# A change to a kernel

A Trainium2 kernel in raw Bass. Each change is traced through the code before it is run; then its result is given, and at the end why.

## The inputs

From the reference program:

~~~python
D_MODEL = 1024
BATCH = 1
SEQ = 256
DEPTH = 2
DEC_BATCH = 8
DEC_SEQ = 8
PAST_LEN = 2048
PAGE_SIZE = 128
D_RNN = D_MODEL
N_RNN_HEADS = 16
RNN_BLOCK = D_RNN // N_RNN_HEADS
RG_CONV_W = 4
RG_C = 8.0
D_CONV = D_MODEL
CC_CONV_W = 31
D_FF = 2816
N_EXPERTS = 8
TOP_K = 2
D_FF_EXPERT = 1408
N_DENSE = (DEPTH + 1) // 2
N_MOE = DEPTH // 2
D_IN = 2 * D_RNN + 2 * D_CONV + 2 * D_MODEL
EPS = 1e-6
kernel_name = "hybrid_rglru_conformer_adaln_moe_step"
_drawn_inputs = setup_inputs
def setup_inputs(seed: int = 0) -> dict:
    key = jax.random.key(seed)
    ks = iter(jax.random.split(key, 48))
    nrm = lambda shape, s: jax.random.normal(next(ks), shape, jnp.float32) * s
    D = D_MODEL
    u = jax.random.uniform(next(ks), (DEPTH, D_RNN), jnp.float32, 0.9, 0.999)
    a0 = u ** (1.0 / RG_C)
    rg_lambda = jnp.log(a0) - jnp.log1p(-a0)
    return {
        "x_prompt": nrm((BATCH, SEQ, D), 1.0),
        "x_sample": nrm((DEC_BATCH, DEC_SEQ, D), 1.0),
        "c_prompt": nrm((BATCH, D), 1.0),
        "c_sample": nrm((DEC_BATCH, D), 1.0),
        "state_rglru_h": nrm((DEPTH, DEC_BATCH, D_RNN), 0.5),
        "state_rglru_conv": nrm((DEPTH, DEC_BATCH, RG_CONV_W - 1, D_RNN), 1.0),
        "state_cconv": nrm((DEPTH, DEC_BATCH, CC_CONV_W - 1, D_CONV), 0.5),
        "ada_w": nrm((DEPTH, D, 6 * D), 0.5 * D ** -0.5),
        "ada_b": nrm((DEPTH, 6 * D), 0.02),
        "norm1_g": 1.0 + nrm((DEPTH, D), 0.02),
        "norm2_g": 1.0 + nrm((DEPTH, D), 0.02),
        "w_in": nrm((DEPTH, D, D_IN), D ** -0.5),
        "rg_conv_w": nrm((DEPTH, RG_CONV_W, D_RNN), RG_CONV_W ** -0.5),
        "rg_conv_b": nrm((DEPTH, D_RNN), 0.02),
        "rg_wa": nrm((DEPTH, N_RNN_HEADS, RNN_BLOCK, RNN_BLOCK), RNN_BLOCK ** -0.5),
        "rg_ba": nrm((DEPTH, D_RNN), 0.02),
        "rg_wx": nrm((DEPTH, N_RNN_HEADS, RNN_BLOCK, RNN_BLOCK), RNN_BLOCK ** -0.5),
        "rg_bx": nrm((DEPTH, D_RNN), 0.02),
        "rg_lambda": rg_lambda,
        "w_branch_a": nrm((DEPTH, D_RNN, D), D_RNN ** -0.5),
        "cc_dw_w": nrm((DEPTH, CC_CONV_W, D_CONV), CC_CONV_W ** -0.5),
        "cc_dw_b": nrm((DEPTH, D_CONV), 0.02),
        "cc_ln_g": 1.0 + nrm((DEPTH, D_CONV), 0.02),
        "cc_ln_b": nrm((DEPTH, D_CONV), 0.02),
        "w_branch_b": nrm((DEPTH, D_CONV, D), D_CONV ** -0.5),
        "b_branch_b": nrm((DEPTH, D), 0.02),
        "w_out": nrm((DEPTH, D, D), D ** -0.5),
        "ffn_w_gate": nrm((N_DENSE, D, D_FF), D ** -0.5),
        "ffn_w_up": nrm((N_DENSE, D, D_FF), D ** -0.5),
        "ffn_w_down": nrm((N_DENSE, D_FF, D), D_FF ** -0.5),
        "moe_router_w": nrm((N_MOE, D, N_EXPERTS), D ** -0.5),
        "moe_router_b": nrm((N_MOE, N_EXPERTS), 0.01),
        "moe_w_gate": nrm((N_MOE, N_EXPERTS, D, D_FF_EXPERT), D ** -0.5),
        "moe_w_up": nrm((N_MOE, N_EXPERTS, D, D_FF_EXPERT), D ** -0.5),
        "moe_w_down": nrm((N_MOE, N_EXPERTS, D_FF_EXPERT, D), D_FF_EXPERT ** -0.5),
        "final_norm_g": 1.0 + nrm((D,), 0.02),
    }
def setup_inputs(seed=0):
    import zlib
    import numpy as np
    out = dict(_drawn_inputs(seed))
    spreads = {}
    factors = {'rg_ba': 8.0, 'rg_bx': 3.862, 'final_norm_g': 2.953}
    for name, (base, spread) in spreads.items():
        noise = np.random.default_rng([zlib.crc32(name.encode()), seed]).standard_normal(out[name].shape)
        drawn = base * np.exp(spread * noise) if base else spread * noise
        out[name] = __import__('jax').numpy.asarray(drawn.astype(out[name].dtype))
    for name, factor in factors.items():
        out[name] = (out[name] * factor).astype(out[name].dtype)
    return out
~~~

## The kernel

This version passes the check below. Parts that the changes do not touch are left out, as marked.

~~~python
from contextlib import ExitStack
from functools import partial
import concourse.bass as bass
from concourse import mybir
F32 = mybir.dt.float32
F32R = mybir.dt.float32r
BF16 = mybir.dt.bfloat16
I32 = mybir.dt.int32
ALU = mybir.AluOpType
ACT = mybir.ActivationFunctionType
AX = mybir.AxisListType
P = 128
DEPTH = 2
D = 1024
NT = D // P
TP = 256
NB, TS = 8, 8
T = TP + NB * TS
NSEQ = 1 + NB
# ... lines 20 to 24 left out
NE = 8
FE = 1408
# ... lines 27 to 34 left out
NSLICE = 12
GG, XR, GA, GB, YR, BA, BB, WO = 0, 16, 24, 32, 40, 48, 56, 64
GU, DN = C_LAYER[0] + PER_LAYER, C_LAYER[0] + PER_LAYER + 2 * NF
# ... lines 38 to 54 left out
GW, DW = FE // 4, D // 4
CAP, NG, GS = 96, 3, 32
NBLK = 14
NLAST, NGL = 3, 2
NGRP = NLAST * NGL + NBLK * NG
HEAD = (("big", 0), ("small", 0), ("big", 1), ("big", 2), ("small", 1), ("big", 3))
BIGS = sum(kind == "big" for kind, _ in HEAD)
WIDTH = {"big": NG, "small": NGL}
HEAD_G = [sum(WIDTH[kind] for kind, _ in HEAD[:n]) for n in range(len(HEAD) + 1)]
HEAD_SRC = [i * NGL if kind == "small" else NLAST * NGL + i * NG for kind, i in HEAD]
OFF_N, OFF_G = len(HEAD) - BIGS, HEAD_G[-1] - NG * BIGS
assert NE - NLAST > BIGS and HEAD[0] == ("big", 0) and HEAD[-1][0] == "big"
TT = (128, 128, 64)
_COL = {}
# ... lines 69 to 73 left out
        _COL[_name, _l] = _n
        _n += _w
for _name, _w in (("fg", NT), ("c", NT * NSEQ), ("wr", NT * NE), ("br", NE)):
    _COL[_name] = _n
    _n += _w
NCOL = _n
# ... lines 80 to 86 left out
LT = T // 4
S_AT = 400
N_BANK = (6, 6, 4, 4, 4)
MEAN_BANK, VAR_BANK = 4, 6
def build(nc, stream, ada, moe, cols_d, cst_d, wrg_d, x_d, rc_d, cc_d, y_o, h_o, rc_o, cc_o):
    with ExitStack() as ctx:
        def sem(name):
            return ctx.enter_context(nc.semaphore(name))
        at = [16512]
        def place(name, shape, dt, offset=None):
            size = 2 if dt == BF16 else 4
            for n in shape[1:]:
                size *= n
            if offset is None:
                offset = at[0]
                at[0] += (size + 31) // 32 * 32
            return nc.alloc_sbuf_tensor_at(name, shape, dt, offset=offset)
        x = place("x", [P, NT, T], F32)
        cols = place("cols", [P, NCOL], F32)
        cst = place("cst", [P, NCST], F32)
        ones = place("ones", [P, P], F32)
# ... lines 108 to 110 left out
        csil = place("csil", [P, NT, 32], F32)
# ... lines 112 to 122 left out
        nbi = place("nbi", [P, 2], I32)
        pick2 = place("pick2", [P, 2 * NSEQ], F32)
        ebi = place("ebi", [P, NBLK + NLAST], I32)
        o_xn = at[0]
# ... lines 127 to 171 left out
        o_e = o_arena + 2 * NT * FE * 4
        o_s = o_ring + 4 * NFE * DW * 4
        hn = place("hn", [P, NT, T], F32, o_xn)
        acc = place("acc", [P, NT, T], F32, o_xn)
        route = place("route", [P, 2560], F32, o_xn + 10240)
        gsil = place("gsil", [P, NG, GW], F32, o_xn + 10240)
        hT = place("hT", [P, NG, NFE, GS], F32, o_xn + 10240 + 4224)
        assert o_xn + 10240 + 2 * 4224 <= o_tmp
        hn_tok = place("hn_tok", [P, 3, D], F32, o_tmp)
        assert o_tmp + 3 * D * 4 <= o_ring
        xg = place("xg", [P, NG, NT, GS], F32, o_s)
        slotid = place("slotid", [P, NGRP], F32, o_s + 3072)
        blk96 = place("blk96", [P, NBLK], F32, o_e + 5120 + 3840 + 704)
# ... lines 185 to 191 stand in the diff
        row = place("row", [P, 4, T], F32, o_e)
        wt = place("wt", [P, NG, T], F32, o_e + 5120)
        assert o_e + 5120 + 3840 <= 229344 and o_e >= o_v
        picked = place("picked", [P, NG, DW], F32, o_tmp)
        rows_d = nc.dram_tensor("token_rows", (T * 4, DW), F32, kind="Internal").ap()
        y = place("y", [P, NG, DW], F32, o_csil)
        ps = [ctx.enter_context(nc.psum_tensor(f"ps{i}", [P, 512], F32)) for i in range(8)]
        def col(name, l, i):
            n = _COL[name, l] if l is not None else _COL[name]
            return cols[:, bass.ds(n + i, 1)]
        def cv(name, l, w):
            n = _COL[name, l] if l is not None else _COL[name]
            return cols[:, n:n + w]
        def ct(name, w):
            return cst[:, _CST[name]:_CST[name] + w]
        ident = ct("ident", P)
# ... lines 208 to 228 left out
        ada_rows = sem("ada_rows")
# ... lines 230 to 241 left out
        hn_ready = sem("hn_ready")
# ... lines 243 to 272 left out
        acc_zero = sem("acc_zero")
        m_done = sem("m_done")
        r_pe = sem("r_pe")
        r_dve = sem("r_dve")
        routed = sem("routed")
# ... lines 278 to 280 left out
        now_ready = sem("now_ready")
# ... lines 282 to 285 left out
        hT_ready = sem("hT_ready")
        y_ready = sem("y_ready")
        wt_ready = sem("wt_ready")
        sc_done = sem("sc_done")
        acc_done = sem("acc_done")
# ... lines 291 to 296 stand in the diff
            prompt = buf[:, i, off:off + TP]
            s = buf[:, i, p0:p0 + NB * w].rearrange("p (b t) -> p b t", b=NB)[:, :, off:off + TS]
            return prompt, s
        def samples(ap):
# ... lines 301 to 303 left out
        def bc_t(ap):
            return ap.unsqueeze(2).broadcast_to([P, NB, TS])
# ... lines 306 to 338 left out
            else:
                e.wait_ge(h_made, (p - GU) // 2 + 1)
        STORES = 16 * 3
        PIECES = NT // 2 + 1
# ... lines 343 to 351 stand in the diff
            e.dma_start(cols[:], cols_d).then_inc(x_in, 16)
            e.dma_start(cst[:], cst_d).then_inc(x_in, 16)
            e.dma_start(x[:], x_d).then_inc(x_in, 16)
            for s in range(NA):
# ... lines 356 to 367 left out
            e.wait_ge(ada_rows, NA)
# ... lines 369 to 373 left out
            for g in range(NSLICE - NA - 2):
                s = g + (NA + 2)
                e.wait_ge(ada_rows, ADA0_AFTER[s])
# ... lines 377 to 392 left out
            e.dma_start(adas[1][0][:], ada[NSLICE]).then_inc(ada_landed[0], 16)
# ... lines 394 to 398 left out
            e.dma_start(adas[1][1][:], ada[NSLICE + 1]).then_inc(ada_landed[1], 16)
            for g in range(5):
                for h in range(2):
                    load(GU + 4 + 8 * g + 4 * h, GU + 8 + 8 * g + 4 * h)
                    e.wait_ge(ada_rows, g * 2 + (NSLICE + h + 1))
                    e.dma_start(adas[1][h][:], ada[g * 2 + (NSLICE + h + 2)]).then_inc(ada_landed[h], 16)
            c1 = C_LAYER[1]
            load(DN, DN + 8)
            e.wait_ge(ada_rows, 2 * NSLICE)
# ... lines 408 to 435 left out
            def fetch(at_, done):
                ex = e.value_load(ebi[0:1, at_], min_val=0, max_val=NE - 1)
# ... lines 438 to 443 left out
            for n in range(1, len(HEAD)):
                kind, i = HEAD[n]
                at_ = i if kind == "big" else NBLK + i
                past, made = WIDTH[HEAD[n - 1][0]], 3 * HEAD_G[n]
                fetch(slice(at_, at_ + 1), (made - 2 * past, made - past, made))
            nbig = e.value_load(nbi[0:1, 0:1], min_val=NE - NLAST, max_val=NBLK)
# ... lines 450 to 457 left out
        def _(e):
            e.memset(ones[:], 1.0).then_inc(const_ready, 1)
            e.memset(eps[:], EPS).then_inc(const_ready, 1)
            e.memset(csil[:], 0.0).then_inc(const_ready, 1)
# ... lines 462 to 505 left out
            e.wait_ge(ada_rows, NA)
# ... lines 507 to 510 left out
            c1 = C_LAYER[1]
            e.wait_ge(chunk_done, c1)
            pads()
            e.wait_ge(norm_ready, 3 * NT)
# ... lines 515 to 532 stand in the diff
                pick(b + OFF_N, NG)
            pick(nbig + OFF_N, NG)
        @block.tensor
        def _(e):
# ... lines 537 to 542 left out
            def main(a, b, xs, ready=None):
                for c in range(a, b):
# ... lines 545 to 547 left out
                    for k in range(NT):
                        if ready is not None and c == a:
                            e.wait_ge(*ready(k))
                        mm = split_mm(ps[s][:, 0:T], wtile(s, k), (xs[0][:, k, :], xs[1][:, k, :]),
                                      k == 0, k == NT - 1)
                    mm.then_inc(chunk_done, 1)
            def first(c, n):
# ... lines 555 to 557 left out
                for k in range(NT):
                    e.wait_ge(hn_ready, NT * n + k + 1)
# ... lines 560 to 562 left out
                for k in range(NT):
                    mm = e.matmul(ps[s][:, TP:T], raw[:, s, k * P:(k + 1) * P], bb[:, k, TP:T], start=k == 0,
                                  stop=k == NT - 1)
                mm.then_inc(chunk_done, 1)
            def plain(a, b, buf, ready=None):
                for c in range(a, b):
# ... lines 569 to 571 left out
                    for k in range(NT):
                        if c == a and ready is not None:
                            e.wait_ge(*ready(k))
                        mm = e.matmul(ps[s][:, 0:T], raw[:, s, k * P:(k + 1) * P], buf[:, k, :], start=k == 0,
                                      stop=k == NT - 1)
                    mm.then_inc(chunk_done, 1)
# ... lines 578 to 587 left out
            def rows(slot, s, n_landed, mk):
                e.wait_ge(ada_landed[slot], n_landed)
                e.wait_ge(row_copied, s + 1)
                for k in range(NT // 2):
                    for q in range(4):
                        kk, h = q // 2 * (NT // 2) + k, q % 2
                        mm = e.matmul(ps[5][32 * q:32 * q + 32, 0:256], csil[:, kk, :], mk[:, kk, 256 * h:256 * (h + 1)],
                                      start=k == 0, stop=k == NT // 2 - 1)
                mm.then_inc(ada_rows, 1)
            def turn(s):
                e.wait_ge(row_copied, s + 2)
                e.wait_ge(mod_copied, s + 1)
                for j in range(2):
                    mm = e.matmul(ps[4][:, T + 2 * NSEQ * j:T + 2 * NSEQ * (j + 1)], modrow[:, j * P:(j + 1) * P],
                                  pick2[:], start=True, stop=True)
                mm.then_inc(ada_turned, 1)
            def stat(buf, waits, bank):
                for i in range(NT):
                    if i in waits:
                        e.wait_ge(*waits[i])
                    for j in range(4):
                        mm = e.matmul(ps[bank][32 * j:32 * j + 32, S_AT:S_AT + LT], ones[:, 0:32],
# ... lines 610 to 626 left out
            for l in range(DEPTH):
# ... lines 628 to 631 left out
                if l == 0:
# ... lines 633 to 644 left out
                    for c in range(28, GB):
                        main(b + c, b + c + 1, xs)
                        e.wait_ge(mod_copied, NSLICE)
                        e.wait_ge(row_copied, NSLICE + 1)
# ... lines 649 to 653 left out
                    e.wait_ge(row_copied, NSLICE + 1)
                    e.wait_ge(mod_copied, NSLICE + 1)
# ... lines 656 to 682 left out
                if l == 0:
# ... lines 684 to 694 left out
                    turn(2 * NSLICE - 1)
                    e.wait_ge(evac_done, EV_MIX + EV_GU)
                    e.wait_ge(mod_copied, 2 * NSLICE + 1)
                    e.wait_ge(h_made, NF)
                    for k in range(NF - 4):
                        split_ready(e, DN + k)
                        for m in range(NT):
                            mm = split_mm(ps[m][:, 0:T], wtile((DN + k) % RING, m), (h_hi[:, k, :], h_lo[:, k, :]),
                                          k == 0, False)
                        mm.then_inc(chunk_done, 1)
                    for m in range(NT):
                        for k in range(NF - 4, NF):
                            if m == 0:
                                split_ready(e, DN + k)
                            mm = split_mm(ps[m][:, 0:T], wtile((DN + k) % RING, m), (h_hi[:, k, :], h_lo[:, k, :]),
                                          False, k == NF - 1)
                            if m == NT - 1:
# ... lines 712 to 756 stand in the diff
                for g in range(groups):
                    for j in range(4):
                        mm = e.matmul(ps[4 + j][:, 0:T], y[32 * j:32 * j + 32, g, h * P:(h + 1) * P],
                                      wt[32 * j:32 * j + 32, g, :], start=g == 0, stop=g == groups - 1)
                        if g == groups - 1:
                            mm.then_inc(sc_done, 1)
            def product(buf, g):
                for k in range(NT):
                    for j in range(4):
                        mm = e.matmul(ps[g][32 * j:32 * j + 32, 0:GW], xg[:, g, k, :], buf[:, j, k, :],
                                      start=k == 0, stop=k == NT - 1)
                mm.then_inc(m_done, 1)
            def expert(n, before, groups, past):
                e.wait_ge(g_landed, n * 64 + 64)
                for g in range(groups):
                    if past:
                        e.wait_ge(y_ready, before + (min(g + 1, past) - past))
                    elif g == 2:
                        e.wait_ge(rows_ready, 1)
                    e.wait_ge(xs_ready, before + (g + 1))
                    product(gbuf, g)
                    if past and g == 0:
                        e.wait_ge(y_ready, before)
# ... lines 780 to 782 left out
                for g in range(groups):
                    e.wait_ge(gsil_ready, before + (g + 1))
# ... lines 785 to 788 left out
                for g in range(groups):
                    e.wait_ge(hT_ready, before + (g + 1))
                    for f in range(NFE):
                        for j in range(4):
                            mm = e.matmul(ps[g][32 * j:32 * j + 32, 0:DW], hT[:, g, f, :], dbuf[:, j, f, :],
                                          start=f == 0, stop=f == NFE - 1)
                    mm.then_inc(m_done, 1)
# ... lines 796 to 801 left out
            e.wait_ge(y_ready, nbig * 3 + (OFF_G + NGL))
# ... lines 803 to 808 left out
        def _(e):
            links = [0]
            def link(ins):
                links[0] += 1
                ins.then_inc(act_c, 1)
                e.wait_ge(act_c, links[0])
            def high(c):
# ... lines 816 to 821 left out
                e.activation(whi[:, s, :], raw[:, s, :], ACT.Copy).then_inc(hi_ready, 1)
# ... lines 823 to 881 left out
            for l in range(DEPTH):
# ... lines 883 to 930 left out
                for j in range(4):
                    for i in (2 * j, 2 * j + 1):
                        e.activation(th[:, i, :], ab[:, i, :], ACT.Tanh, scale=sp8[:, l, i:i + 1])
                        ins = e.activation(ab[:, i, :], ab[:, i, :], ACT.Exp, scale=sp8[:, l, i:i + 1])
# ... lines 935 to 950 left out
                for p in range(4):
                    e.wait_ge(prod_summed, 2 * NT * l + 4 * (p + 1))
                    for i in (2 * p, 2 * p + 1):
                        ins = e.activation(v[:, i, TP:T], v[:, i, TP:T], ACT.Identity, bias=col("ccb", l, i))
                    ins.then_inc(v_pair, 1)
                e.wait_ge(q_ready, 2 * l + 2)
                load_sqrt()
                for h in range(2):
                    e.wait_ge(q_ready, 2 * l + h + 1)
                    e.activation(q_hi[:, 4 * h:4 * h + 4, :], gy[:, 4 * h:4 * h + 4, :], ACT.Copy).then_inc(q_high, 1)
# ... lines 961 to 991 left out
                if l == 0:
                    ada_copy(NSLICE)
                    for c in range(GU, DN):
# ... lines 995 to 1001 left out
                        if j == 1:
                            mod_copy(1, NSLICE + g)
                        if j == 3 and g < 11:
                            ada_copy(NSLICE + 1 + g)
                    mod_copy(1, 2 * NSLICE - 1)
                    for c in range(DN + RING, DN + NF):
                        high(c)
# ... lines 1009 to 1025 stand in the diff
                e.activation(row[:, 2 * h:2 * h + 2, 0:TP], ps[3 + 4 * h][:].rearrange("p (n t) -> p n t", n=2),
                             ACT.Copy).then_inc(rows_ready, 1)
            def expert(n, before, made, groups, past):
                for g in range(groups):
                    e.wait_ge(m_done, made + (g + 1))
                    if past:
                        e.wait_ge(hT_ready, before + (min(g + 1, past) - past))
                    e.activation(gsil[:, g, :], ps[g][:, 0:GW], ACT.Silu).then_inc(gsil_ready, 1)
                if past:
                    e.wait_ge(sc_done, n * 8)
                for g in range(groups):
                    e.wait_ge(m_done, made + (2 * groups + g + 1))
                    e.activation(y[:, g, :], ps[g][:, 0:DW], ACT.Copy).then_inc(y_ready, 1)
            for n, (kind, _) in enumerate(HEAD):
                expert(n, HEAD_G[n], 3 * HEAD_G[n], WIDTH[kind], WIDTH[HEAD[n - 1][0]] if n else 0)
            with e.Fori(BIGS, nbig) as b:
                expert(b + OFF_N, b * 3 + OFF_G, b * 9 + 3 * OFF_G, NG, NG)
            expert(nbig + OFF_N, nbig * 3 + OFF_G, nbig * 9 + 3 * OFF_G, NGL, NG)
            e.wait_ge(wt_ready, nbig + (OFF_N + 1))
# ... lines 1045 to 1047 left out
        def _(e):
            links = [0]
            def link(ins):
                links[0] += 1
                ins.then_inc(dve_c, 1)
                e.wait_ge(dve_c, links[0])
# ... lines 1054 to 1107 left out
            def tap(out, src, w, b, k, acc, lag):
                if k == 0:
                    if conv_n[0]:
                        e.wait_ge(conv_step, conv_n[0] - (min(lag, 2) - 1))
                    ins = e.tensor_scalar(acc, src, w, b, ALU.mult, ALU.add)
# ... lines 1113 to 1192 left out
            for l in range(DEPTH):
# ... lines 1194 to 1306 left out
                if l == 0:
# ... lines 1308 to 1314 left out
                        link(e.tensor_tensor(hf, ps[(c + 1) % RING][:, 0:T], hf, ALU.mult))
                        link(e.tensor_copy(h_hi[:, f, :], hf))
                        low(1, h_lo[:, f, :], h_hi[:, f, :], hf).then_inc(h_made, 1)
                        chunk_low(c + 1 + RING)
# ... lines 1319 to 1324 stand in the diff
                        else:
                            e.wait_ge(chunk_done, DN + NF)
                        residual(l, 40, i, ps[i][:, 0:T], x_upd)
# ... lines 1328 to 1341 stand in the diff
            link(e.tensor_reduce(lane[:, 0:1], R(R_REL, P), AX.X, ALU.add))
            link(e.tensor_tensor(lane[:, 4:5], lane[:, 0:1], pm, ALU.subtract))
            link(e.tensor_scalar(lane[:, 4:5], lane[:, 4:5], 1.0 / GS, None, ALU.mult))
            link(e.tensor_scalar(lane[:, 0:1], lane[:, 0:1], 4.0, None, ALU.mult))
            for t in (1, 2):
# ... lines 1347 to 1451 stand in the diff
            e.sem_inc(routed, 1)
# ... lines 1453 to 1464 stand in the diff
                    e.transpose(xg[:, g, :, :].rearrange("p k s -> p (k s)"), picked[:, g, :]).then_inc(xs_ready, 1)
            def follow(seen, at_, groups):
                e.wait_ge(xs_ready, seen)
                e.tensor_copy(now[:, 0:groups], source[:, bass.ds(at_, groups)]).then_inc(now_ready, 1)
            tokens(48, NG)
# ... lines 1470 to 1474 left out
            def weights(at_, groups, step):
                for g, part in enumerate((std, rstd, mean)[:groups]):
                    number = slotid[:, bass.ds(at_ + g, 1)]
                    e.scalar_tensor_tensor(out=wt[:, g, :], in0=row[:, 0, :], scalar=number, in1=row[:, 2, :],
                                           op0=ALU.is_equal, op1=ALU.mult).then_inc(moe_step, 1)
                    e.scalar_tensor_tensor(out=part[:], in0=row[:, 1, :], scalar=number, in1=row[:, 3, :],
                                           op0=ALU.is_equal, op1=ALU.mult).then_inc(moe_step, 1)
                e.wait_ge(moe_step, step + 2 * groups)
                for g, part in enumerate((std, rstd, mean)[:groups]):
                    ins = e.tensor_tensor(wt[:, g, :], wt[:, g, :], part[:], ALU.add)
                ins.then_inc(wt_ready, 1)
            def turned(g):
                for j in range(4):
                    for r in range(4):
# ... lines 1489 to 1491 left out
                        ins = e.transpose(hT[32 * q:32 * q + 32, g, f:f + n, :], blocks_)
                ins.then_inc(hT_ready, 1)
            def hidden(groups, made, done):
                for g in range(groups):
                    e.wait_ge(m_done, made + (groups + g + 1))
# ... lines 1497 to 1567 left out
    cols = np.concatenate(pk, 1)
    f = np.arange(P)
    sel = np.zeros((P, NSEQ), np.float32)
# ... lines 1571 to 1588 left out
    ins = [nc.dram_tensor("in_" + k, v.shape, F32, kind="ExternalInput").ap() for k, v in arrays.items()]
# ... lines 1590 to 1599 left out
~~~

## The check

Each version is built for the chip and then run in the instruction-level simulator with its race detector on. The run must end, and the outputs must be finite and agree with the reference within bounds. A version can fail by a data race, a semaphore race, a deadlock, NaN or inf, wrong values, a read of memory that it has not written, or a refusal by the build. The simulator fills memory that was never written with NaN and refuses most reads of bytes that still belong to an earlier tile.

## Change 1, to the kernel above

~~~diff
--- before.py
+++ after.py
@@ -185,7 +185,10 @@
         source = place("source", [P, NGRP + NG], I32, o_s + 3072 + 256)
         now = place("now", [P, NG], I32, o_s + 3072 + 224)
         lane = place("lane", [P, 8], F32, o_s + 3072 + 192)
-        iota32 = place("iota32", [P, P], F32, o_e + 5120 + 3840)
+        selb = place("selb", [P, 24], BF16, o_xn + 10240 + 2368 * 4)
+        trib = place("trib", [P, P], BF16, o_xn + 10240 + 2384 * 4)
+        oneb = place("oneb", [P, P], BF16, o_xn + 10240 + 2448 * 4)
+        offi = place("offi", [P, 6], I32, o_xn + 10240 + 2520 * 4)
         segs = place("segs", [P, NGRP], F32, o_e + 5120 + 3840 + 512)
         assert o_e + 5120 + 3840 + 704 + 64 <= 229344
         assert o_s + 3072 + 512 <= o_arena
@@ -291,6 +294,7 @@
         x_final = sem("x_final")
         y_out = sem("y_out")
         r_act = sem("r_act")
+        wr_wide = sem("wr_wide")
         def seg(buf, i, hist, off):
             w = hist + TS
             p0 = hist + TP
@@ -343,9 +347,9 @@
         CONVS = NT * (KC + 2 * KR)
         R_SEL, R_P, R_T, R_W, R_C, R_N, R_BASE = 0, 24, 48, 64, 88, 112, 144
         R_A, R_B = 160, 352
-        R_REL, R_M, R_V = 560, 720, 768
-        R_D, R_IN, R_X, R_HIT = 800, 1088, 1376, 1664
-        R_S = 2440
+        R_REL, R_E, R_V = 560, 720, 768
+        R_IN, R_HIT, R_PART, R_TIE, R_THR, R_CAPS, R_ONE = 1088, 1664, 1856, 2240, 2304, 2328, 2360
+        R_S = 2512
         block = ctx.enter_context(nc.Block())
         @block.sync
         def _(e):
@@ -515,18 +519,18 @@
             low(c1 + 4, c1 + 10)
             mixer(1, 10)
             e.wait_ge(m_ready, 2 * NT)
-            e.wait_ge(r_pe, 2)
+            e.wait_ge(r_pe, 4)
             e.memset(acc[:], 0.0).then_inc(acc_zero, 1)
-            def pick(n, groups):
+            def pick(n, groups, lines=now):
                 e.wait_ge(now_ready, n + 1)
                 e.sem_inc(now_seen, 1)
                 for g in range(groups):
                     e.indirect_dma_start(out=picked[:, g, :], out_offset=None, in_=rows_d[:, :],
-                                         in_offset=bass.IndirectOffsetOnAxis(ap=now[:, g:g + 1], axis=0)
+                                         in_offset=bass.IndirectOffsetOnAxis(ap=lines[:, g:g + 1], axis=0)
                                          ).then_inc(picked_landed, 16)
             e.wait_ge(rows_out, 48)
             for n, (kind, _) in enumerate(HEAD):
-                pick(n, WIDTH[kind])
+                pick(n, WIDTH[kind], now if n else source[:, HEAD_SRC[0]:HEAD_SRC[0] + NG])
             e.wait_ge(routed, 1)
             nbig = e.value_load(nbi[0:1, 0:1], min_val=NE - NLAST, max_val=NBLK)
             with e.Fori(BIGS, nbig) as b:
@@ -712,45 +716,56 @@
                                 mm.then_inc(chunk_done, 1)
                             elif k == NF - 1:
                                 mm.then_inc(down_done, 1)
-            e.wait_ge(hn_ready, 4 * NT)
+            e.wait_ge(wr_wide, 1)
             e.wait_ge(hs_ready, 4)
-            for t, m in enumerate(TT):
-                for k in range(NT):
-                    n = _COL["wr"] + k * NE
-                    mm = e.matmul(ps[0][0:m, t * NE:(t + 1) * NE], hn[:, k, t * P:t * P + m],
-                                  cols[:, n:n + NE], start=k == 0, stop=k == NT - 1)
+            for k in range(NT):
+                e.wait_ge(hn_ready, 3 * NT + k + 1)
+                j = k % 4
+                mm = e.matmul(ps[0][32 * j:32 * j + 32, 0:T], csil[:, k, :], hn[:, k, :], start=k < 4, stop=k >= 4)
             mm.then_inc(r_pe, 1)
-            for t, m in enumerate(TT):
-                for i in range(NT):
+            def to_tokens(t, i0, i1):
+                m = TT[t]
+                for i in range(i0, i1):
                     mm = e.transpose(ps[2 + 2 * t + i // 4][0:m, (i % 4) * P:(i % 4 + 1) * P],
                                      hn[:, i, t * P:t * P + m], ident)
+                return mm
+            to_tokens(0, 0, 3)
+            e.wait_ge(r_act, 1)
+            e.wait_ge(wr_wide, 2)
+            for t in range(3):
+                part = route[:, R_PART + t * P:R_PART + (t + 1) * P]
+                mm = e.matmul(ps[1][:, 64 + t * NE:64 + (t + 1) * NE], part, ct("sel", NSEQ)[:, 0:NE], start=True,
+                              stop=True)
             mm.then_inc(r_pe, 1)
+            to_tokens(0, 3, NT)
+            to_tokens(1, 0, NT).then_inc(r_pe, 1)
             e.wait_ge(r_dve, 2)
-            sel = route[:, R_SEL:R_SEL + 24]
-            for t in range(4):
-                for u in range(3 if t == 0 else t):
-                    w = ones[:] if t == 0 or u < t - 1 else ct("tri", P)
-                    mm = e.matmul(ps[1][:, t * NE:(t + 1) * NE], w, sel[:, u * NE:(u + 1) * NE], start=u == 0,
-                                  stop=u == (2 if t == 0 else t - 1))
+            for t in range(3):
+                own = selb[:, t * NE:(t + 1) * NE]
+                e.matmul(ps[1][:, (t + 1) * NE:32].rearrange("p (u e) -> p u e", e=NE), oneb[:],
+                         own.unsqueeze(1).broadcast_to([P, 3 - t, NE]), start=t == 0, stop=False)
+                mm = e.matmul(ps[1][:, t * NE:(t + 1) * NE], trib[:], own, start=False, stop=t == 2)
             mm.then_inc(r_pe, 1)
+            to_tokens(2, 0, NT).then_inc(r_pe, 1)
             e.wait_ge(r_dve, 3)
             for n in range(2):
                 for t, m in enumerate(TT):
-                    hit = R_HIT + (3 * n + t) * P
+                    hit = R_HIT + (3 * n + t) * GS
                     inn = R_IN + (3 * n + t) * NGRP
-                    mm = e.matmul(ps[0][:, 0:NGRP], route[0:m, hit:hit + P], route[0:m, inn:inn + NGRP],
-                                  start=n + t == 0, stop=n + t == 3)
+                    for q in range(4):
+                        mm = e.matmul(ps[0][32 * q:32 * q + 32, 0:NGRP], route[0:m, hit:hit + GS],
+                                      route[0:m, inn:inn + NGRP], start=n + t == 0, stop=n + t == 3)
             mm.then_inc(r_pe, 1)
-            e.wait_ge(routed, 1)
-            nbig = e.value_load(nbi[0:1, 0:1], min_val=NE - NLAST, max_val=NBLK)
+            e.wait_ge(r_dve, 4)
             e.wait_ge(hn_part, 6)
-            e.wait_ge(r_dve, 4)
             for t, m in enumerate(TT):
                 for n in range(4):
                     bank, at_ = (2, n * 64) if t == 2 else (3 + 4 * (n // 2), n % 2 * TP + t * P)
                     mm = e.matmul(ps[bank][:, at_:at_ + m], route[0:m, R_V + 3 * n + t:R_V + 3 * n + t + 1].broadcast_to(
                         [m, P]), ident[0:m, 0:m], start=True, stop=True)
             mm.then_inc(r_pe, 1)
+            e.wait_ge(routed, 1)
+            nbig = e.value_load(nbi[0:1, 0:1], min_val=NE - NLAST, max_val=NBLK)
             def scatter(n, h, groups):
                 if not (h == 0 and isinstance(n, int) and n == 1):
                     e.wait_ge(acc_done, n * 8 + (4 * h - 8))
@@ -1009,17 +1024,19 @@
                     load_sqrt()
                     for m in range(1, NT):
                         square(2, m - 1)
+            e.wait_ge(r_pe, 1)
+            e.activation(route[:, R_PART:R_PART + T], ps[0][:, 0:T], ACT.Copy).then_inc(r_act, 1)
             e.wait_ge(r_dve, 1)
-            e.activation(route[:, R_P:R_P + 24], route[:, R_P:R_P + 24], ACT.Exp).then_inc(r_act, 1)
-            e.wait_ge(r_pe, 2)
+            e.activation(route[:, R_E:R_E + 24], route[:, R_E:R_E + 24], ACT.Exp).then_inc(r_act, 1)
             for t, m in enumerate(TT):
+                e.wait_ge(r_pe, 5 if t == 2 else 3)
                 for h in range(2):
                     e.activation(hn_tok[0:m, t, :].rearrange("p (j k c) -> p k j c", j=4, c=32)[:, 4 * h:4 * h + 4],
                                  ps[2 + 2 * t + h][0:m, :].rearrange("p (k j c) -> p k j c", j=4, c=32), ACT.Copy
                                  ).then_inc(hn_part, 1)
             e.wait_ge(routed, 1)
             nbig = e.value_load(nbi[0:1, 0:1], min_val=NE - NLAST, max_val=NBLK)
-            e.wait_ge(r_pe, 5)
+            e.wait_ge(r_pe, 7)
             e.activation(row[:, :, TP:T], ps[2][:, 0:4 * 64].rearrange("p (n t) -> p n t", n=4), ACT.Copy
                          ).then_inc(rows_ready, 1)
             for h in range(2):
@@ -1319,6 +1336,9 @@
                     finish_mod(1, 0, 48)
                     for c in range(DN + RING, DN + NF):
                         chunk_low(c)
+                    e.wait_ge(ada_rows, 2 * NSLICE)
+                    e.tensor_copy(csil[:, :, 0:NE], cv("wr", None, NT * NE).rearrange("p (k e) -> p k e", e=NE)
+                                  ).then_inc(wr_wide, 1)
                     for i in range(NT):
                         if i < NT - 1:
                             e.wait_ge(down_done, i + 1)
@@ -1328,14 +1348,21 @@
             R = lambda off, n: route[:, off:off + n]
             S3 = lambda ap: ap.rearrange("p (t e) -> p t e", e=NE)
             bias = cv("br", None, NE).unsqueeze(1).broadcast_to([P, 3, NE])
+            before = ct("jlt", NE * NE)
+            link(e.tensor_scalar(R(R_TIE, 64), before, -1.2e-38, 1.2e-38, ALU.mult, ALU.add))
+            link(e.memset(R(R_THR, 24), 2.0))
+            link(e.memset(route[64:128, R_THR + 16:R_THR + 24], 0.0))
+            e.memset(R(R_PART + T, 3 * P - T), 0.0).then_inc(wr_wide, 1)
+            link(e.memset(R(R_ONE, 8), 1.0))
+            link(e.tensor_scalar(R(R_CAPS, 3), ct("iota", P)[:, 0:3], float(CAP), float(CAP), ALU.mult, ALU.add))
+            link(e.tensor_copy(trib[:], ct("tri", P)))
+            link(e.tensor_copy(oneb[:], ones[:]))
             pm = R(R_V + 12, 1)
             rest = R(R_REL, GS)
-            link(e.tensor_scalar(blk96[:], ct("blk", NBLK), CAP / P, float(NLAST * NGL * GS), ALU.mult, ALU.add))
+            link(e.tensor_scalar(blk96[:], ct("blk", NBLK), CAP / P, float(NLAST * NGL * GS + 1), ALU.mult, ALU.add))
             link(e.tensor_reduce(rest, ident.rearrange("p (q c) -> p c q", c=GS), AX.X, ALU.add))
             link(e.tensor_tensor(rest, rest, ct("iota", P)[:, 0:GS], ALU.mult))
             link(e.tensor_reduce(pm, rest, AX.X, ALU.add))
-            link(e.tensor_tensor(iota32[:].rearrange("p (q c) -> p q c", c=GS), ct("iota", P)[:, 0:GS].unsqueeze(
-                1).broadcast_to([P, 4, GS]), ct("iota", P)[:, 0:GS].unsqueeze(1).broadcast_to([P, 4, GS]), ALU.max))
             link(e.tensor_scalar(segs[:], ct("iota", P)[:, 0:NGRP], float(GS), 1.0, ALU.mult, ALU.add))
             link(e.tensor_scalar(slotid[:], segs[:], pm, None, ALU.add))
             link(e.tensor_tensor(R(R_REL, P), ident, ct("iota", P), ALU.mult))
@@ -1347,105 +1374,102 @@
                 ins = e.tensor_scalar(lane[:, t:t + 1], lane[:, 0:1], 4.0 * P * t, None, ALU.add)
             link(ins)
             link(e.tensor_scalar(R(R_S, 8), ct("eidx", NE), 1.0, None, ALU.min))
-            link(e.memset(R(R_P, 24), 0.0))
-            e.wait_ge(r_pe, 1)
-            link(e.tensor_copy(R(R_P, 16), ps[0][:, 0:16]))
-            link(e.tensor_copy(route[0:64, R_P + 16:R_P + 24], ps[0][0:64, 16:24]))
             pp = R(R_P, 24)
-            link(e.tensor_tensor(S3(pp), S3(pp), bias, ALU.add))
+            ex = R(R_E, 24)
+            bc3 = lambda ap: ap.unsqueeze(2).broadcast_to([P, 3, NE])
+            g4 = lambda ap: ap.rearrange("p (t e j) -> p t e j", e=NE, j=NE)
+            e.wait_ge(r_pe, 2)
+            link(e.tensor_tensor(S3(pp), S3(ps[1][:, 64:88]), bias, ALU.add))
             link(e.tensor_reduce(R(R_T, 3), S3(pp), AX.X, ALU.max))
-            bc3 = lambda ap: ap.unsqueeze(2).broadcast_to([P, 3, NE])
-            e.tensor_tensor(S3(pp), S3(pp), bc3(R(R_T, 3)), ALU.subtract).then_inc(r_dve, 1)
-            e.wait_ge(r_act, 1)
-            link(e.tensor_reduce(R(R_T, 3), S3(pp), AX.X, ALU.add))
-            link(e.reciprocal(R(R_T + 4, 3), R(R_T, 3)))
-            link(e.tensor_tensor(S3(pp), S3(pp), bc3(R(R_T + 4, 3)), ALU.mult))
+            e.tensor_tensor(S3(ex), S3(pp), bc3(R(R_T, 3)), ALU.subtract).then_inc(r_dve, 1)
             pj = S3(pp).unsqueeze(2).broadcast_to([P, 3, NE, NE])
             pe_ = S3(pp).unsqueeze(3).broadcast_to([P, 3, NE, NE])
-            g4 = lambda ap: ap.rearrange("p (t e j) -> p t e j", e=NE, j=NE)
-            link(e.tensor_tensor(g4(R(R_A, 192)), pj, pe_, ALU.is_gt))
-            link(e.tensor_tensor(g4(R(R_B, 192)), pj, pe_, ALU.is_equal))
-            before = ct("jlt", NE * NE)
-            link(e.tensor_tensor(R(R_B, 192).rearrange("p (t m) -> p t m", t=3),
-                                 R(R_B, 192).rearrange("p (t m) -> p t m", t=3),
-                                 before.unsqueeze(1).broadcast_to([P, 3, NE * NE]), ALU.mult))
-            link(e.tensor_tensor(R(R_A, 192), R(R_A, 192), R(R_B, 192), ALU.add))
+            link(e.tensor_tensor(g4(R(R_A, 192)), pj, pe_, ALU.subtract))
+            by_t = R(R_A, 192).rearrange("p (t m) -> p t m", t=3)
+            link(e.tensor_tensor(by_t, by_t, R(R_TIE, 64).unsqueeze(1).broadcast_to([P, 3, NE * NE]), ALU.is_ge))
             link(e.tensor_reduce(S3(R(R_C, 24)), g4(R(R_A, 192)), AX.X, ALU.add))
-            sel = R(R_SEL, 24)
-            link(e.tensor_scalar(sel, R(R_C, 24), 2.0, None, ALU.is_lt))
-            link(e.memset(route[64:128, R_SEL + 16:R_SEL + 24], 0.0))
-            e.tensor_tensor(R(R_W, 24), sel, pp, ALU.mult).then_inc(r_dve, 1)
+            sel = selb[:]
+            e.tensor_tensor(sel, R(R_C, 24), R(R_THR, 24), ALU.is_lt).then_inc(r_dve, 1)
+            e.wait_ge(r_act, 2)
+            link(e.tensor_reduce(R(R_T, 3), S3(ex), AX.X, ALU.add))
+            link(e.reciprocal(R(R_T + 4, 3), R(R_T, 3)))
+            e.wait_ge(r_pe, 4)
             e.wait_ge(r_dve, 2)
+            held = ps[1][:, 24:32]
+            rank = S3(ps[1][:, 0:24])
+            row8 = lambda ap: ap.unsqueeze(1).broadcast_to([P, 3, NE])
+            small_, nsm, fin, big, upto, cut, base, move, past = (R(R_A + 8 * q, 8) for q in range(9))
+            over = R(R_A + 72, 24)
+            nbigf = upto[:, NE - 1:NE]
+            link(e.tensor_tensor(over.rearrange("p (e n) -> p e n", n=3), held.unsqueeze(2).broadcast_to([P, NE, 3]),
+                                 R(R_CAPS, 3).unsqueeze(1).broadcast_to([P, NE, 3]), ALU.is_gt))
+            link(e.tensor_reduce(past, over.rearrange("p (e n) -> p e n", n=3), AX.X, ALU.add))
+            link(e.scalar_tensor_tensor(out=small_, in0=past, scalar=-float(CAP), in1=held, op0=ALU.mult, op1=ALU.add))
+            link(e.scalar_tensor_tensor(out=small_, in0=small_, scalar=float(NGL * GS), in1=R(R_S, 8), op0=ALU.is_le,
+                                        op1=ALU.mult))
+            link(e.tensor_tensor_scan(nsm, R(R_ONE, 8), small_, 0.0, ALU.mult, ALU.add))
+            link(e.scalar_tensor_tensor(out=fin, in0=nsm, scalar=float(NLAST), in1=small_, op0=ALU.is_le, op1=ALU.mult))
+            link(e.scalar_tensor_tensor(out=big, in0=past, scalar=1.0, in1=fin, op0=ALU.add, op1=ALU.subtract))
+            e.tensor_scalar(cut, big, float(CAP), None, ALU.mult)
+            link(e.tensor_tensor_scan(upto, R(R_ONE, 8), big, 0.0, ALU.mult, ALU.add))
+            first_slot = NLAST * NGL * GS
+            e.tensor_tensor(base, upto, big, ALU.subtract)
+            link(e.tensor_scalar(move, upto, -float(CAP), -float(first_slot + NGL * GS), ALU.mult, ALU.add))
+            link(e.tensor_scalar(base, base, float(CAP), float(first_slot + 1), ALU.mult, ALU.add))
+            link(e.scalar_tensor_tensor(out=move, in0=nsm, scalar=float(NGL * GS), in1=move, op0=ALU.mult, op1=ALU.add))
+            slot = R(R_C, 24)
+            e.tensor_tensor(S3(slot), rank, row8(base), ALU.add)
+            link(e.tensor_tensor(S3(over), rank, row8(cut), ALU.is_ge))
+            link(e.tensor_tensor(S3(over), S3(over), row8(move), ALU.mult))
+            link(e.tensor_tensor(slot, slot, over, ALU.add))
+            link(e.tensor_tensor(slot, slot, sel, ALU.mult))
+            val = lambda n: R(R_V + 3 * n, 3)
+            val2 = lambda n: R(R_V + 6 * n, 6)
+            link(e.tensor_reduce(val(0), S3(slot), AX.X, ALU.max))
+            link(e.tensor_reduce(val(1), S3(slot), AX.X, ALU.add))
+            link(e.tensor_tensor(val(1), val(1), val(0), ALU.subtract))
+            NS = NGRP
+            off, head = R(R_B, 6), R(R_B + 8, 6)
+            hits = R(R_HIT, 6 * GS).rearrange("p (q c) -> p q c", c=GS)
+            link(e.tensor_scalar(offi[:], val2(0), -1.0, None, ALU.add))
+            link(e.tensor_scalar(offi[:], offi[:], GS - 1, None, ALU.bitwise_and))
+            link(e.tensor_copy(off, offi[:]))
+            link(e.tensor_tensor(head, val2(0), off, ALU.subtract))
+            link(e.tensor_tensor(hits, off.unsqueeze(2).broadcast_to([P, 6, GS]), ct("iota", P)[:, 0:GS].unsqueeze(
+                1).broadcast_to([P, 6, GS]), ALU.is_equal))
+            e.tensor_tensor(R(R_IN, 6 * NS).rearrange("p (q n) -> p q n", n=NS), head.unsqueeze(2).broadcast_to(
+                [P, 6, NS]), segs[:].unsqueeze(1).broadcast_to([P, 6, NS]), ALU.is_equal)
+            hit4 = hits.rearrange("p (n t) c -> p n t c", n=2)
+            e.tensor_tensor(hit4, hit4, lane[:, 0:3].unsqueeze(1).unsqueeze(3).broadcast_to([P, 2, 3, GS]), ALU.mult
+                            ).then_inc(r_dve, 1)
+            link(e.tensor_tensor(S3(ex), S3(ex), bc3(R(R_T + 4, 3)), ALU.mult))
+            link(e.tensor_tensor(R(R_W, 24), sel, ex, ALU.mult))
             link(e.tensor_reduce(R(R_T, 3), S3(R(R_W, 24)), AX.X, ALU.add))
             link(e.tensor_scalar(R(R_T, 3), R(R_T, 3), 1e-30, None, ALU.max))
             link(e.reciprocal(R(R_T + 4, 3), R(R_T, 3)))
             link(e.tensor_tensor(S3(R(R_W, 24)), S3(R(R_W, 24)), bc3(R(R_T + 4, 3)), ALU.mult))
-            e.wait_ge(r_pe, 3)
-            link(e.tensor_copy(R(R_N, 32), ps[1][:, 0:32]))
-            held = R(R_N, 8)
-            blocks = R(R_T, 8)
-            link(e.tensor_scalar(blocks, held, float(CAP), 1.0, ALU.is_gt, ALU.add))
-            for n in (2 * CAP, 3 * CAP):
-                link(e.scalar_tensor_tensor(out=blocks, in0=held, scalar=float(n), in1=blocks, op0=ALU.is_gt,
-                                            op1=ALU.add))
-            sq8 = lambda ap: ap.rearrange("p (e j) -> p e j", j=NE)
-            by_e = lambda ap: ap.unsqueeze(1).broadcast_to([P, NE, NE])
-            row8 = lambda ap: ap.unsqueeze(1).broadcast_to([P, 3, NE])
-            small_, nsm, fin, big, cut, move = (R(R_S + 8 * q, 8) for q in range(1, 7))
-            nbigf = R(R_S + 56, 1)
-            link(e.scalar_tensor_tensor(out=small_, in0=blocks, scalar=-float(CAP), in1=held, op0=ALU.mult, op1=ALU.add))
-            link(e.scalar_tensor_tensor(out=small_, in0=small_, scalar=float(NGL * GS - CAP), in1=R(R_S, 8), op0=ALU.is_le,
-                                        op1=ALU.mult))
-            link(e.tensor_tensor(sq8(R(R_A, 64)), by_e(small_), sq8(before), ALU.mult))
-            link(e.tensor_reduce(nsm, sq8(R(R_A, 64)), AX.X, ALU.add))
-            link(e.scalar_tensor_tensor(out=fin, in0=nsm, scalar=float(NLAST), in1=small_, op0=ALU.is_lt, op1=ALU.mult))
-            link(e.tensor_tensor(big, blocks, fin, ALU.subtract))
-            link(e.tensor_tensor(sq8(R(R_A, 64)), by_e(big), sq8(before), ALU.mult))
-            e.tensor_reduce(nbigf, big, AX.X, ALU.add)
-            e.tensor_scalar(cut, big, float(CAP), None, ALU.mult)
-            link(e.tensor_reduce(R(R_BASE, 8), sq8(R(R_A, 64)), AX.X, ALU.add))
-            e.tensor_tensor(move, R(R_BASE, 8), big, ALU.add)
-            link(e.tensor_scalar(R(R_BASE, 8), R(R_BASE, 8), float(CAP), float(NLAST * NGL * GS), ALU.mult, ALU.add))
-            link(e.tensor_scalar(move, move, -float(CAP), -float(NLAST * NGL * GS), ALU.mult, ALU.add))
-            link(e.scalar_tensor_tensor(out=move, in0=nsm, scalar=float(NGL * GS), in1=move, op0=ALU.mult, op1=ALU.add))
-            slot = R(R_C, 24)
-            rank = S3(R(R_N + 8, 24))
-            e.tensor_tensor(S3(slot), rank, row8(R(R_BASE, 8)), ALU.add)
-            link(e.tensor_tensor(rank, rank, row8(cut), ALU.is_ge))
-            link(e.tensor_tensor(rank, rank, row8(move), ALU.mult))
-            link(e.tensor_tensor(S3(slot), S3(slot), rank, ALU.add))
-            link(e.scalar_tensor_tensor(out=slot, in0=slot, scalar=1.0, in1=sel, op0=ALU.add, op1=ALU.mult))
-            val = lambda n: R(R_V + 3 * n, 3)
-            link(e.tensor_reduce(val(0), S3(slot), AX.X, ALU.max))
-            link(e.tensor_reduce(val(1), S3(slot), AX.X, ALU.add))
-            link(e.tensor_tensor(val(1), val(1), val(0), ALU.subtract))
-            NS = NGRP
-            d6 = R(R_D, 6 * NS).rearrange("p (q n) -> p q n", n=NS)
-            link(e.tensor_tensor(d6, R(R_V, 6).unsqueeze(2).broadcast_to([P, 6, NS]),
-                                 segs[:].unsqueeze(1).broadcast_to([P, 6, NS]), ALU.subtract))
-            link(e.tensor_scalar(R(R_IN, 6 * NS), R(R_D, 6 * NS), 0.0, None, ALU.is_ge))
-            link(e.scalar_tensor_tensor(out=R(R_IN, 6 * NS), in0=R(R_D, 6 * NS), scalar=float(GS),
-                                        in1=R(R_IN, 6 * NS), op0=ALU.is_lt, op1=ALU.mult))
-            link(e.tensor_tensor(R(R_X, 6 * NS), R(R_IN, 6 * NS), R(R_D, 6 * NS), ALU.mult))
-            link(e.tensor_reduce(R(R_A, 6), R(R_X, 6 * NS).rearrange("p (q n) -> p q n", n=NS), AX.X, ALU.add))
-            for q in range(6):
-                ins = e.tensor_scalar(R(R_HIT + q * P, P), iota32[:], R(R_A + q, 1), lane[:, q % 3:q % 3 + 1],
-                                      ALU.is_equal, ALU.mult)
-            ins.then_inc(r_dve, 1)
-            e.wait_ge(r_pe, 4)
+            e.wait_ge(r_pe, 6)
             link(e.tensor_scalar(source[:, 0:NS], ps[0][:, 0:NS], lane[:, 4:5], None, ALU.add))
-            e.tensor_copy(now[:], source[:, HEAD_SRC[0]:HEAD_SRC[0] + NG]).then_inc(now_ready, 1)
+            e.sem_inc(now_ready, 1)
+            mine = R(R_A + 96, 48).rearrange("p (n t e) -> p n t e", n=2, e=NE)
+            both = lambda ap: S3(ap).unsqueeze(1).broadcast_to([P, 2, 3, NE])
+            link(e.tensor_tensor(mine, both(slot), val2(0).rearrange("p (n t) -> p n t", n=2).unsqueeze(3).broadcast_to(
+                [P, 2, 3, NE]), ALU.is_equal))
+            link(e.tensor_tensor(mine, mine, both(R(R_W, 24)), ALU.mult))
+            e.tensor_reduce(val2(1), R(R_A + 96, 48).rearrange("p (q e) -> p q e", e=NE), AX.X, ALU.add
+                            ).then_inc(r_dve, 1)
             link(e.tensor_copy(nbi[:, 0:1], nbigf))
             be = R(R_REL, NBLK * NE).rearrange("p (b e) -> p b e", e=NE)
-            link(e.tensor_tensor(be, R(R_BASE, 8).unsqueeze(1).broadcast_to([P, NBLK, NE]),
+            link(e.tensor_tensor(be, base.unsqueeze(1).broadcast_to([P, NBLK, NE]),
                                  blk96[:].unsqueeze(2).broadcast_to([P, NBLK, NE]), ALU.is_le))
             link(e.tensor_reduce(R(R_T, NBLK), be, AX.X, ALU.add))
             link(e.tensor_scalar(R(R_T, NBLK), R(R_T, NBLK), -1.0, None, ALU.add))
             link(e.tensor_copy(ebi[:, 0:NBLK], R(R_T, NBLK)))
+            link(e.tensor_scalar(R(R_T + 16, NLAST), ct("iota", P)[:, 0:NLAST], 1.0, None, ALU.add))
             of_last = R(R_REL, NLAST * NE).rearrange("p (i e) -> p i e", e=NE)
             link(e.tensor_tensor(small_, fin, ct("eidx", NE), ALU.mult))
             link(e.tensor_tensor(of_last, nsm.unsqueeze(1).broadcast_to([P, NLAST, NE]),
-                                 ct("iota", P)[:, 0:NLAST].unsqueeze(2).broadcast_to([P, NLAST, NE]), ALU.is_equal))
+                                 R(R_T + 16, NLAST).unsqueeze(2).broadcast_to([P, NLAST, NE]), ALU.is_equal))
             link(e.tensor_tensor(of_last, of_last, small_.unsqueeze(1).broadcast_to([P, NLAST, NE]), ALU.mult))
             link(e.tensor_reduce(R(R_T, NLAST), of_last, AX.X, ALU.add))
             link(e.tensor_copy(ebi[:, NBLK:NBLK + NLAST], R(R_T, NLAST)))
@@ -1453,12 +1477,6 @@
             nbig = e.value_load(nbi[0:1, 0:1], min_val=NE - NLAST, max_val=NBLK)
             S_END = NLAST * NGL
             link(e.tensor_copy(source[:, bass.ds(nbig * 3 + S_END, NG)], source[:, S_END - NGL:S_END - NGL + NG]))
-            for n in range(2):
-                link(e.tensor_tensor(S3(R(R_A, 24)), S3(slot), val(n).unsqueeze(2).broadcast_to([P, 3, NE]),
-                                     ALU.is_equal))
-                link(e.tensor_tensor(R(R_A, 24), R(R_A, 24), R(R_W, 24), ALU.mult))
-                link(e.tensor_reduce(val(2 + n), S3(R(R_A, 24)), AX.X, ALU.add))
-            e.sem_inc(r_dve, 1)
             def tokens(landed, groups):
                 e.wait_ge(picked_landed, landed)
                 for g in range(groups):
~~~

### Trace

1. The diff, in order.
   - Placement: `iota32` goes. `selb`, `trib`, `oneb` and `offi` are placed inside `route`, at words 2368, 2384, 2448 and 2520.
   - Semaphore `wr_wide` is added.
   - The `R_*` offsets are rearranged.
   - Pool: the wait before `e.memset(acc[:], 0.0)` goes from `r_pe` 2 to 4. The first `pick` reads `source` instead of `now`.
   - PE: the router uses widened `csil` into `ps[0]`, then `ps[1][:, 64:88]`. Transposes are split by `to_tokens`. Ranks use bf16, hits use four quadrants, and the `routed` wait moves later.
   - ACT: `R_PART` copy added, `r_pe` waits renumbered.
   - DVE: `csil[:, :, 0:NE]` is filled with the router weights. Routing arithmetic is rewritten, and the weight values are computed before `routed`.

2. Placement. `NGRP` = 3*2 + 14*3 = 48.
   - `R_IN` spans 1088..1376, `R_HIT` 1664..1856, `R_PART` 1856..2240, `R_TIE` 2240..2304 and `R_THR` 2304..2328.
   - `R_CAPS` spans 2328..2331, `R_ONE` 2360..2368, `selb` 2368..2380, `trib` 2384..2448, `oneb` 2448..2512, `R_S` 2512..2520 and `offi` 2520..2526.
   - Nothing overlaps, and the end is below `route`'s 2560 words. `R_T + 16` is word 64, the start of `R_W`, but the last read of `R_W` (the `mine` product) is linked before it.

3. Is `csil` free when DVE overwrites it? DVE executes `e.wait_ge(ada_rows, 2 * NSLICE)`, and each `rows` call increments once after its reads of `csil`; 24 covers all 24 slices. PE then waits `wr_wide` 1. Column 8 may keep an old condition value, but `ct("sel", NSEQ)[:, 0:NE]` takes eight columns. The definition of `sel` is partly left out, so its 32-row period is not confirmed here.

4. Router matmuls. For k = 0..3 each quadrant j = k starts, and for k = 4..7 it accumulates. The Trainium skill's PSUM page says the clear is per bank and written quadrant, so the four groups do not disturb each other. ACT copies T = 320 columns to words 1856..2176, and DVE zeroes 2176..2240 under `wr_wide` 2. PE waits `r_act` 1 and `wr_wide` 2. Every byte of the three 128-column parts is written first.

5. Ranks in `ps[1]`.
   - t=0: the ones matmul starts and writes columns 8..32; `trib` without start writes 0..8, whose bits are clear, so it overwrites.
   - t=1: ones adds to 16..32 and `trib` adds to 8..16.
   - t=2: ones adds to 24..32 and `trib` adds to 16..24.
   - Columns 24..32 end as the totals, which is what `held` reads, and 0..24 as ranks. DVE's read of 64..88 is complete before `r_dve` 2, so the bank is not shared at once.

6. Selection and ties. `R_TIE` is 0 where `before` is 1 and 1.2e-38 elsewhere. Equal logits therefore count only for an earlier expert, and j = e gives 0 >= 1.2e-38, false. Rows 64..127 of tile 2 have threshold 0, so their `selb` is 0. The order of logits matches the order of softmax values.

7. Semaphore counts on PE, in program order.
   - `r_pe` 1: after the `ps[0]` loop.
   - `r_pe` 2: after the three part matmuls.
   - `r_pe` 3: `to_tokens(1, 0, NT)`.
   - `r_pe` 4: the rank matmuls.
   - `r_pe` 5: `to_tokens(2, 0, NT)`.
   - `r_pe` 6: hits.
   - `r_pe` 7: values.
   
   ACT waits 1, then 3 for t = 0 and 1, 5 for t = 2, and 7 for rows. DVE waits 2, 4 and 6. These match the producers.

8. Does Pool's wait match too? The lines are `e.wait_ge(r_pe, 4)` and `e.memset(acc[:], 0.0).then_inc(acc_zero, 1)`. The placements are `hn = place("hn", [P, NT, T], F32, o_xn)` and `acc = place("acc", [P, NT, T], F32, o_xn)`: the same 10240 bytes per partition. The memset destroys `hn`, so every reader of `hn` must have finished.

9. Readers of `hn` on PE: the router loop (before 1), `to_tokens(0, 0, 3)` (before 2), `to_tokens(0, 3, NT)` and `to_tokens(1, 0, NT)` (by 3), and `to_tokens(2, 0, NT)`. The last one reads `hn[:, i, 256:320]` for i = 0..7, and is issued after the matmul that raises `r_pe` to 4. Its own completion raises `r_pe` to 5. At value 4 none of its eight transposes needs to have run.

10. Could another Pool wait cover them? The waits printed in front are `norm_ready` 3*NT, `m_ready` 2*NT and `r_pe` 4. The first two concern the mixer and norm, produced before the router; `m_ready` cannot follow tile 2's transposes. `e.wait_ge(rows_out, 48)` stands after the memset. PE does not wait on `acc_zero` before `to_tokens(2, 0, NT)`: the only wait between the preceding block and it is `r_dve` 2, before the ranks. In the old code `r_pe` 2 was raised after all 24 transposes, so the memset was ordered there. Now a Pool write of `hn` bytes and PE reads of the same bytes have no edge between them.

11. Do the two overlap in practice? Both become eligible when the rank matmul completes: PE issues eight transposes at once and Pool begins 2560 elements per partition. Depending on timing, late tiles could also be read as zero. The missing edge is independent of timing.

12. Remaining places, briefly. `pick(0)` reads `source[:, 6:9]`; DVE's `sem_inc(now_ready, 1)` follows a linked write, and the later write starts at `nbig * 3 + 6`, at least 21. The hit index is masked with 31 after subtracting 1: slot 1 gives off 0 and head 1, matching `segs`. An unselected value 0 gives off 31 and head -31, matching no segment. `nsm` is now inclusive and is compared with 1..3 and `is_le` 3, consistently. The `blk96` +1 matches the +1 in `base`. DVE `bitwise_and` acts on int32. None of these fails.

13. Forecast: arithmetic, PSUM flags and other counts hold. The fault met first, on every schedule, should be the unordered pair of Pool's `acc` memset and PE's tile-2 reads of `hn`, which the race detector should report; wrong values would only be its consequence.

Verdict before the run: it fails with a data race (chance of passing: 4 in 100).

### Result

The version failed with a data race.

~~~text
RaceCondition: Single-core race (core 0)
WRITE(acc_104) without proper synchronization with prior op READ(hn_103) which is PE instruction #5538, but this WRITE is only synchronized with PE instructions through #5537.
Prior Instruction I-8107 :  PE Matmult out=[dt.float32@ps6_set:[[512, 64], [1, 128]]] in=[dt.float32@cst_51_set:[[479, 128], [1, 128]], dt.float32@hn_103_set+256:[[2560, 128], [1, 64]]] start_tensor_calc=True stop_tensor_calc=True is_transpose=True tile_size=(128, 64) tile_position=(0, 0) 
Current Instruction I-1698 :  PL Memset wait:S[r_pe]>=4 out=[dt.float32@acc_104_set:[[2560, 128], [1, 2560]]] mode=Const constant=0  update:S[acc_zero]++1
~~~

## Trying a fix

Steps 8 to 10 already found this fault. The message's write is Pool's memset of acc, waiting r_pe>=4; its read is PE instruction #5538, a tile-2 transpose of hn from column 256 into ps6, one past #5537. Only `to_tokens(2, 0, NT)`, which raises r_pe to 5, ends the reads of hn.

~~~diff
--- before.py
+++ after.py
@@ -520,5 +520,5 @@
             mixer(1, 10)
             e.wait_ge(m_ready, 2 * NT)
-            e.wait_ge(r_pe, 4)
+            e.wait_ge(r_pe, 5)
             e.memset(acc[:], 0.0).then_inc(acc_zero, 1)
             def pick(n, groups, lines=now):
~~~

At r_pe 5 the last tile-2 transpose has completed, and all earlier readers of hn come before it in PE order, so the memset is ordered after every read. PE reaches 5 without needing acc_zero, picks or routed, so no cycle arises. The count of r_pe stays 7 and no space moves. The remaining risk is a second fault in the rewritten routing, in the PSUM banks or the reused words of route, that the race hid. Chance of passing: 82 in 100.

The patched version passed the check.

The run confirms that the wait for 5 cures the race and that no second fault shows for the simulated inputs; the patched version was not run on a chip. The memset may no longer overlap tile 2's transposes, an overlap that was never safe. No part of the change is lost, and the printed lines show no other wait to mend. The claims of the try hold on recount.

## Why change 1 failed

An overwrite of reused bytes by another engine than the one that reads them must be ordered after their last read, under whichever name they are read: by a wait that covers an increment attached to that read, or to a later compute instruction or drain of the reading engine, or by another chain of waits. The rule rests on the placement and the increments in the code. Before the change all 24 transposes came ahead of the second increment of `r_pe`, and Pool's wait for 2 covered them.

The increment attached to the last transpose is enough: the Trainium skill's PSUM page states that matmuls complete in program order and that engine-attached updates fire on completion.

On a chip the result could be wrong: the Trainium skill's overview page says the engines run independently and that unsynchronized access to the same memory is a real hazard, so tile 2's tokens could be transposed as zeros. Not run on a chip.

The trace in hindsight. The forecast was right, and steps 8 to 10 decided it. A recount of step 9 finds its readers and increments correct. Step 10's list of the waits printed in front is incomplete: Pool's `e.wait_ge(ada_rows, NA)` and `e.wait_ge(chunk_done, c1)` are printed there too. The message shows that neither covers the transpose, so the conclusion stands, and it settles the step's question about another covering wait. Step 11 is wrong that both become eligible when the rank matmul completes: only Pool's memset waits for that, while the transposes follow the rank matmuls in PE's order with no wait between them. The last sentence of step 6 holds only up to rounding: distinct logits may give equal rounded softmax values, which the old code then ordered by expert. The patched version, which differs from the failing one only in this wait, bears out steps 4 to 7 and 12 for the inputs simulated; whether equal logits occurred in them is not shown. Step 3 rested partly on the left-out definition of `sel`, and step 10 on producers of `norm_ready` and `m_ready` that are left out.

To carry over. When reads of a buffer are moved behind a later increment of a counting semaphore, recount every wait on that semaphore that guards an overwrite, including one through another name placed at the same offset.
